# A change to a kernel

A Trainium2 kernel in raw Bass. Each change is traced through the code before it is run; then its result is given, and at the end why.

## The inputs

From the reference program:

~~~python
D_MODEL = 1024
BATCH = 1
SEQ = 512
DEPTH = 1
DEC_BATCH = 8
DEC_SEQ = 4
PAST_LEN = 4096
PAGE_SIZE = 128
D_MIX = D_MODEL
D_CONV = D_MIX // 2
CONV_GROUPS = 8
CONV_W = 3
D_MLSTM = D_MIX - D_CONV
MLSTM_HEADS = 4
MLSTM_DH = D_MLSTM // MLSTM_HEADS
MLSTM_CHUNK = 64
D_IN = 3 * D_CONV + 4 * D_MLSTM + 2 * MLSTM_HEADS
PEER_HEADS = 8
PEER_NKEYS = 128
PEER_NEXP = PEER_NKEYS * PEER_NKEYS
PEER_DKEY = 256
PEER_DHALF = PEER_DKEY // 2
PEER_TOPK = 16
PEER_BLOCK = 256
EPS = 1e-6
kernel_name = "hybrid_conv_mlstm_peer_adaln_step"
_drawn_inputs = setup_inputs
def setup_inputs(seed: int = 0) -> dict:
    key = jax.random.key(seed)
    ks = jax.random.split(key, 32)
    nrm = jax.random.normal
    f32 = jnp.float32
    D = D_MODEL
    return {
        "x_prompt": nrm(ks[0], (BATCH, SEQ, D), f32),
        "x_sample": nrm(ks[1], (DEC_BATCH, DEC_SEQ, D), f32),
        "c_prompt": nrm(ks[2], (BATCH, D), f32),
        "c_sample": nrm(ks[3], (DEC_BATCH, D), f32),
        "state_conv": 0.5 * nrm(ks[4], (DEPTH, DEC_BATCH, CONV_W - 1, D_CONV), f32),
        "state_mlstm_C": 0.1 * nrm(ks[5], (DEPTH, DEC_BATCH, MLSTM_HEADS, MLSTM_DH, MLSTM_DH), f32),
        "state_mlstm_n": 0.1 * nrm(ks[6], (DEPTH, DEC_BATCH, MLSTM_HEADS, MLSTM_DH), f32),
        "state_mlstm_m": 0.5 * nrm(ks[7], (DEPTH, DEC_BATCH, MLSTM_HEADS), f32),
        "w_mod": 0.5 * D ** -0.5 * nrm(ks[8], (DEPTH, D, 6 * D), f32),
        "b_mod": 0.02 * nrm(ks[9], (DEPTH, 6 * D), f32),
        "g_mix": 1.0 + 0.02 * nrm(ks[10], (DEPTH, D), f32),
        "w_in": D ** -0.5 * nrm(ks[11], (DEPTH, D, D_IN), f32),
        "w_conv": CONV_W ** -0.5 * nrm(ks[12], (DEPTH, CONV_W, D_CONV), f32),
        "b_i": 0.1 * nrm(ks[13], (DEPTH, MLSTM_HEADS), f32),
        "b_f": jnp.linspace(3.0, 6.0, MLSTM_HEADS, dtype=f32)[None, :] + 0.1 * nrm(ks[14], (DEPTH, MLSTM_HEADS), f32),
        "g_conv": 1.0 + 0.02 * nrm(ks[15], (DEPTH, D_CONV), f32),
        "g_mlstm": 1.0 + 0.02 * nrm(ks[16], (DEPTH, D_MLSTM), f32),
        "w_out": D_MIX ** -0.5 * nrm(ks[17], (DEPTH, D_MIX, D), f32),
        "g_ffn": 1.0 + 0.02 * nrm(ks[18], (DEPTH, D), f32),
        "w_pq": D ** -0.5 * nrm(ks[19], (DEPTH, D, PEER_HEADS * PEER_DKEY), f32),
        "sub_keys": PEER_DHALF ** -0.5 * nrm(ks[20], (DEPTH, 2, PEER_HEADS, PEER_NKEYS, PEER_DHALF), f32),
        "u_tab": D ** -0.5 * nrm(ks[21], (DEPTH, PEER_NEXP, D), f32),
        "v_tab": nrm(ks[22], (DEPTH, PEER_NEXP, D), f32),
        "g_final": 1.0 + 0.02 * nrm(ks[23], (D,), f32),
    }
def setup_inputs(seed=0):
    import zlib
    import numpy as np
    out = dict(_drawn_inputs(seed))
    spreads = {}
    factors = {'g_conv': 50.509, 'g_mlstm': 50.652, 'g_final': 25.113, 'g_ffn': 14.475}
    for name, (base, spread) in spreads.items():
        noise = np.random.default_rng([zlib.crc32(name.encode()), seed]).standard_normal(out[name].shape)
        drawn = base * np.exp(spread * noise) if base else spread * noise
        out[name] = __import__('jax').numpy.asarray(drawn.astype(out[name].dtype))
    for name, factor in factors.items():
        out[name] = (out[name] * factor).astype(out[name].dtype)
    return out
~~~

## The kernel

This version passes the check below. Parts that the changes do not touch are left out, as marked.

~~~python
from contextlib import ExitStack
import concourse.bass as bass
from concourse import mybir
F32 = mybir.dt.float32
F32R = mybir.dt.float32r
U32 = mybir.dt.uint32
ALU = mybir.AluOpType
ACT = mybir.ActivationFunctionType
AXX = mybir.AxisListType.X
P = 128
D = 1024
KT = D // P
TP = 512
NB, NL = 8, 4
TS = NB * NL
T = TP + TS
HF = T // 2
NH = 4
DH = 128
DC = 512
CT = DC // P
NSEQ = 1 + NB
# ... lines 23 to 36 stand in the diff
BIG = 1.0e30
EPS = 1e-6
VEC = {}
_at = 0
for _name, _n in (("g_mix", KT), ("g_ffn", KT), ("g_final", KT), ("g_conv", CT), ("g_mlstm", NH),
                  ("w_conv", 3 * CT), ("b_mod", 6 * KT)):
    VEC[_name] = (_at, _at + _n)
    _at += _n
NVEC = _at
# ... lines 46 to 56 left out
STEP_TOK = TB // 4
# ... lines 58 to 60 left out
NIT = 2 * P
L2_DOTS = 10
N_SHUF = 56
G_FIRST, G_SPAN = 57, 60
# ... lines 65 to 78 stand in the diff
    return [st for st in range(NSTEP) if G_FIRST + st * G_SPAN // NSTEP == n]
def sparse_until(n):
    due = NIT - 152 + min(152, (n - NCH + 1) * 13 // 10)
# ... lines 82 to 92 left out
def build(nc, a, o):
    with ExitStack() as ctx:
        base, top = 17408, 229344
        ctx.enter_context(nc.sbuf_tensor("arena", [P, (top - 16512) // 4 - 8], F32))
        def at(name, shape, offset, dt=F32):
            n = 4
            for s in shape[1:]:
                n *= s
            assert base <= offset and offset + n <= top and offset % 32 == 0, (name, offset, n)
            return nc.alloc_sbuf_tensor_at(name, shape, dt, offset=offset)
        pos = [base]
        def keep(name, shape, dt=F32):
# ... lines 105 to 107 left out
            t = at(name, shape, pos[0], dt)
            pos[0] += -(-n // 32) * 32
            return t
        xT = keep("xT", [P, KT, T])
        mod = keep("mod", [P, 6 * KT, NSEQ])
        amod = keep("amod", [P, 2, KT, NSEQ])
        vec = keep("vec", [P, NVEC])
        ident = keep("ident", [P, P])
        ones = keep("ones", [P, P])
        iota = keep("iota", [P, P])
        cmask = keep("cmask", [P, P])
        smask = keep("smask", [TS, TS])
        bmask = keep("bmask", [TS, NB])
        sel = keep("sel", [NH, NH, P])
        eps = keep("eps", [P, 1])
        idle = keep("idle", [P, 2])
        pos_ct = pos[0]
        cT = keep("cT", [P, KT, NSEQ])
        pos_sq = pos[0]
        sq = keep("sq", [P, 2, T])
        rs = keep("rs", [P, T])
        fsel = keep("fsel", [P, CT + NH, GR])
# ... lines 130 to 136 stand in the diff
        H_AT = SPL_AT + 32768
        Z_AT = H_AT + 34816
        C_AT = Z_AT + 34816
        TAIL = C_AT + 17408 + 8224 + 768
        TAIL += -TAIL % 32
        raw = at("raw", [P, RAW, KT, P], RAW_AT)
        wHi = at("wHi", [P, 2, KT, P], WS_AT, F32R)
        wLo = at("wLo", [P, 2, KT, P], WS_AT + 8192, F32R)
        assert WS_AT + 16384 <= H_AT
        hHi = at("hHi", [P, KT, T], H_AT, F32R)
        hLo = at("hLo", [P, KT, T], H_AT + 17408, F32R)
        zq = at("zq", [P, NH, T], Z_AT)
        zk = at("zk", [P, NH, T], Z_AT + 8704)
        zv = at("zv", [P, NH, T], Z_AT + 2 * 8704)
        zo = at("zo", [P, NH, T], Z_AT + 3 * 8704)
        hf = at("hf", [P, KT, T], C_AT)
        xc = at("xc", [P, CT, T], C_AT)
        bg = at("bg", [P, CT, T], C_AT + 8704)
        up = at("up", [P, CT, 2 + TP], C_AT + 17408)
        us = at("us", [P, CT, NB, 2 + NL], C_AT + 17408 + 8224)
        row_li = at("row_li", [P, T], TAIL)
        row_lf = at("row_lf", [NH, T], TAIL + 2176)
        row_t = at("row_t", [NH, T], TAIL + 2 * 2176)
        row_b = at("row_b", [NH, T], TAIL + 3 * 2176)
        row_r = at("row_r", [NH, T], TAIL + 4 * 2176)
        row_m = at("row_m", [NH, T], TAIL + 5 * 2176)
        row_z = rs[0:NH]
        small = at("small", [NH, 64], TAIL + 6 * 2176)
        gbias, m0 = small[:, 0:2], small[:, 2:10]
# ... lines 166 to 172 stand in the diff
        grp = at("grp", [GR, T], TAIL + 2176)
        erow = at("erow", [GR, T], TAIL + 2 * 2176)
        drow = at("drow", [GR, T], TAIL + 3 * 2176)
        grHi = at("grHi", [GR, T], C_AT + 17408 + 2 * 2176, F32R)
        grLo = at("grLo", [GR, T], C_AT + 17408 + 3 * 2176, F32R)
        mp = [MIX_AT]
        def mix(name, shape, dt=F32):
            n = 4
            for s in shape[1:]:
                n *= s
            t = at(name, shape, mp[0], dt)
            mp[0] += -(-n // 32) * 32
            assert mp[0] <= RAW_AT, name
            return t
        ktok = mix("ktok", [P, NH + 1, DH])
        vtok = mix("vtok", [P, NH + 1, DH])
        vw = mix("vw", [P, NH, DH + 1])
        er = mix("er", [P, EW + TS])
        vsw = mix("vsw", [TS, DH])
# ... lines 192 to 205 stand in the diff
        ix = at("ix", [P, NST, HP, PK], Z_AT + 50432, mybir.dt.uint16)
        keys = at("keys", [P, HP, NKEY], Z_AT + 53024)
        tHi = at("tHi", [P, SPL, KT, P], TAB_AT, F32R)
        tLo = at("tLo", [P, SPL, KT, P], TAB_AT + 16384, F32R)
        ug = at("ug", [P, UG, D], SPL_AT)
# ... lines 211 to 215 left out
        tab = at("tab", [P, TABS, KT, P], TAIL)
        identR = at("identR", [P, P], TAIL + 16384, F32R)
        zp = [Z_AT]
# ... lines 219 to 254 left out
        ps = ctx.enter_context(nc.psum_tensor("ps", [P, 8, 512], F32))
# ... lines 256 to 268 left out
        def sem(name):
            return ctx.enter_context(nc.semaphore(name))
        s_vec = sem("small_inputs_landed")
        s_cond = sem("conditions_landed")
        s_x = sem("x_landed")
        s_const = sem("constants_ready")
        s_raw = [sem(f"raw_landed{i}") for i in range(RAW)]
        s_silu = sem("silu_ready")
        s_sq = sem("square_ready")
        s_ssq = sem("square_added")
        s_nrm = sem("square_sum_done")
# ... lines 280 to 285 stand in the diff
        s_hhi = sem("h_hi_ready")
        s_hlo = sem("h_lo_ready")
        s_whi = sem("w_hi_ready")
        s_wlo = sem("w_lo_ready")
# ... lines 290 to 369 left out
            def link(ins):
                n[0] += 1
                ins.then_inc(s, 1)
                eng.wait_ge(s, n[0])
            return link
        def col(name, i=0):
            return vec[:, VEC[name][0] + i:VEC[name][0] + i + 1]
        def span(name):
            return vec[:, VEC[name][0]:VEC[name][1]]
        def smp(ap):
            return ap.rearrange("p k (b l) -> p k b l", l=NL)
        def over(ap, n):
            return ap.unsqueeze(len(ap.shape)).broadcast_to(list(ap.shape) + [n])
        block = ctx.enter_context(nc.Block())
# ... lines 384 to 399 stand in the diff
            p = AT_UNIT[1]
            for h in range(NH):
                until = AT_UNIT[[26, 29, 32, 35][h]]
# ... lines 403 to 405 left out
                sp.wait_ge(s_stc, h + 1)
                sp.dma_start(o["C_s"][:, h], csb[:]).then_inc(s_out, 16)
                if h + 1 < NH:
                    sp.wait_ge(s_out, 16 * (h + 1))
                    sp.dma_start(csb[:], a["C0"][:, h + 1]).then_inc(s_c0, 16)
            sp.dma_start(o["C_p"], cst[:]).then_inc(s_out, 16)
            sp.dma_start(o["n_p"], npo[:]).then_inc(s_out, 16)
            sp.dma_start(o["n_s"], nso[:]).then_inc(s_out, 16)
            sp.dma_start(o["m"], mout).then_inc(s_out, 16)
            sp.wait_ge(s_convout, 1)
            sp.dma_start(o["conv_p"], cp[:]).then_inc(s_out, 16)
            sp.dma_start(o["conv_s"], cs[:]).then_inc(s_out, 16)
            for q in range(p, AT_UNIT[U_PQ]):
                load(q)
            sp.wait_ge(s_gbc, CT + NH)
            sp.dma_start(keys[:], a["keys"]).then_inc(s_key, 16)
            for q in range(AT_UNIT[U_PQ], len(STREAM)):
                load(q)
            def table(n):
                if n >= TABS:
                    sp.wait_ge(s_tlo, n - TABS + 1)
                sp.dma_start(tab[:, n % TABS], a["tab"][n].rearrange("p (k e) -> p k e", k=KT)).then_inc(s_tab[n % TABS], 16)
            def gelu_back(c):
                if c >= 4:
                    sp.wait_ge(s_alo, c - 3)
                sp.dma_start(gin[:, c % 4], ga_dram[c]).then_inc(s_gin[c % 4], 16)
            def gates_back(q):
                if q >= 2:
                    sp.wait_ge(s_alo, 4 * (q - 1))
                sp.dma_start(gt[:, q % 2], gt_dram[q].rearrange("p b (c t) -> p b c t", c=4)).then_inc(s_gt[q % 2], 16)
            sp.wait_ge(s_out, 160)
            for n in range(NCH - 4):
                table(n)
            sp.wait_ge(s_gst2, 16 * (NTB + 1))
            for b in range(2):
                sp.wait_ge(s_gas[b], 16 * 8)
# ... lines 442 to 449 left out
            for b in range(2):
                sp.wait_ge(s_gas[b], 16 * 65)
# ... lines 452 to 460 left out
            for k in range(KT):
                sp.wait_ge(s_yo, k + 1)
                sp.dma_start(o["y"][:, k], yo[:, k]).then_inc(s_out, 16)
            sp.wait_ge(s_out, 16 * (10 + KT))
        @block.gpsimd
        def _(pool):
            link = linker(pool, s_pch)
            pool.memset(ident[:], 0.0)
            pool.memset(cmask[:], 1.0)
            pool.memset(smask[:], 1.0)
# ... lines 471 to 476 stand in the diff
            pool.affine_select(out=bsel[:], in_=bsel[:], compare_op=ALU.is_ge, fill=0.0, base=63,
# ... lines 478 to 483 stand in the diff
                               pattern=[[1, P]], channel_multiplier=-1)
            link(pool.affine_select(out=bmask[:], in_=bmask[:], compare_op=ALU.is_ge, fill=0.0, base=0,
                                    pattern=[[-NL, NB]], channel_multiplier=1))
            pool.affine_select(out=bmask[:], in_=bmask[:], compare_op=ALU.is_ge, fill=0.0, base=NL - 1,
                               pattern=[[NL, NB]], channel_multiplier=-1)
            link(pool.affine_select(out=smask[:], in_=smask[:], compare_op=ALU.is_ge, fill=0.0, base=0,
# ... lines 490 to 499 stand in the diff
            def gather(q):
                if q == 0:
                    pool.wait_ge(s_eidx, 1)
# ... lines 503 to 511 left out
        def _(pe):
            mm = nc.tensor.matmul
            def square_sum(r):
                pe.wait_ge(s_ssq, KT * (r + 1))
                for h in range(2):
                    last = mm(ps[:, 4 + h, 0:HF], ones[:], rs[:, h * HF:(h + 1) * HF], start=True, stop=True)
                last.then_inc(s_nrm, 1)
            def unit(n, free, made=None):
                pe.wait_ge(s_wlo, n + 1)
                if free:
                    pe.wait_ge(s_ev, free)
                for k in range(KT):
                    if made is not None:
                        pe.wait_ge(s_hlo, made + k + 1)
                    hi, lo = wHi[:, n % 2, k, :], wLo[:, n % 2, k, :]
                    for w, x, first, end in ((lo, hHi, k == 0, False), (hi, hHi, False, False),
                                             (hi, hLo, False, k == KT - 1)):
# ... lines 529 to 552 stand in the diff
                    for h in range(NH):
                        mm(ps[:, 6, 40 * h:40 * h + TS + NB], sel[:, h, :], small[:, 10:50], start=True, stop=True)
                    for w, src in enumerate((row_r, row_li)):
                        for i in range(NH + 1):
                            m = P if i < NH else TS
                            c = 160 + (w * (NH + 1) + i) * NH
                            last = nc.tensor.transpose(ps[0:m, 6, c:c + NH], src[0:NH, i * P:i * P + m], ident[0:NH, 0:NH])
                    last.then_inc(s_col, 1)
            def conv_unit(n):
                if n is not None:
                    unit(n, n)
            def group_sum(i):
                pe.wait_ge(s_gsq, i + 1)
                for slot, src in ((0, i), (1, CT + i)):
                    for q in range(2):
                        last = mm(ps[0:GR, q, 0:HF], fsel[:, src, :], sq[:, slot, q * HF:(q + 1) * HF],
                                  start=(slot == 0), stop=(slot == 1))
                last.then_inc(s_gst, 1)
            for h in range(NH):
                if h == 0:
                    pe.wait_ge(s_ev, U_CONV)
# ... lines 574 to 580 left out
                nc.tensor.transpose(ps[0:TS, 2, P:2 * P], zv[:, h, TP:T], ident[:]).then_inc(s_tok, 1)
                mm(ps[:, 6, :], sel[:, h, :], row_m[:, 0:TP], start=True, stop=True)
                mm(ps[:, 5, 320:320 + TS], sel[:, h, :], row_m[:, TP:T], start=True, stop=True).then_inc(s_bc, 1)
# ... lines 584 to 588 left out
                mm(ps[0:TS, 5, 256:256 + TS], zk[:, h, TP:T], zq[:, h, TP:T], start=True, stop=True).then_inc(s_sp, 1)
# ... lines 590 to 603 left out
                mm(ps[:, 2, 256:256 + TS], vtok[0:TS, NH, :], er[0:TS, EW:EW + TS], start=False, stop=True).then_inc(s_num, 1)
                if h == 0:
                    pe.wait_ge(s_mods, 1)
# ... lines 607 to 610 left out
                mm(ps[0:GR, 5, 288:288 + TS], dsel[0:TS, h, :], er[0:TS, EW:EW + TS], start=False, stop=True).then_inc(s_den, 1)
# ... lines 612 to 616 left out
                mm(ps[:, 2, 136:136 + NB], ktok[0:TS, NH, :], wsm[:], start=True, stop=True)
                for i, b in enumerate((3, 4)):
                    last = mm(ps[:, b, :], ktok[0:TS, NH, :], vsm[:, 4 * i:4 * i + 4, :], start=True, stop=True)
# ... lines 620 to 625 left out
            for i in range(CT + NH):
                if i >= 4:
                    pe.wait_ge(s_y, i - 1)
                rows = slice(0, 8) if i < CT else slice(32, GR)
                for x in (grHi, grLo):
                    for h in range(2):
                        last = mm(bcast_pair(i)[:, h], bselr[rows, i % 4, :], x[rows, h * HF:(h + 1) * HF],
                                  start=(x is grHi), stop=(x is grLo))
# ... lines 634 to 645 stand in the diff
                for i, t0 in enumerate(STILES):
                    last = mm(ps[:, b + i // 4, i % 4 * P:(i % 4 + 1) * P], qT[:, j % 2, t0:t0 + P], keys[:, j, :],
                              start=True, stop=True)
# ... lines 649 to 657 left out
            for k in range(KT):
                for x in (hHi, hLo):
                    last = mm(h_rows[:, k * P:(k + 1) * P], x[:, k, TD:T], identR[:], start=(x is hHi), stop=(x is hLo))
            last.then_inc(s_hr, 1)
            def product(n, hi_in, lo_in, bank):
# ... lines 663 to 704 left out
        def _(act):
            link = linker(act, s_ach)
            f = nc.scalar.activation
            def square(r, k):
                if r:
                    act.wait_ge(s_x1, KT * (r - 1) + k + 1)
                if k >= 2 or r:
                    act.wait_ge(s_ssq, KT * r + k - 1)
                f(sq[:, k % 2], xT[:, k], ACT.Square).then_inc(s_sq, 1)
            def rms(r):
                act.wait_ge(s_nrm, r + 1)
                f(rs[:].rearrange("p (h t) -> p h t", h=2), ps[:, 4:6, 0:HF], ACT.Sqrt, bias=eps[:], scale=1.0 / D).then_inc(s_rms, 1)
            def hi_part(n):
                if n >= NU:
                    return
                p = AT_UNIT[n]
                act.wait_ge(s_raw[p % RAW], 16 * (p // RAW + 1))
                if n >= 2:
                    act.wait_ge(s_pj, n - 1)
                nc.scalar.copy(wHi[:, n % 2], raw[:, p % RAW]).then_inc(s_whi, 1)
            def h_hi_samples(r):
                act.wait_ge(s_smp, r + 1)
                nc.scalar.copy(hHi[:, :, TP:T], hf[:, :, TP:T]).then_inc(s_hhs, 1)
            def h_hi(r, k):
                act.wait_ge(s_xn, KT * r + k + 1)
                f(hHi[:, k, 0:TP], hf[:, k, 0:TP], ACT.Identity, bias=mod[:, 3 * r * KT + k, 0:1]).then_inc(s_hhi, 1)
            def evacuate(n, out, func=ACT.Identity, scale=1.0):
                act.wait_ge(s_pj, n + 1)
                f(out.rearrange("p (h t) -> p h t", h=2), pair(n), func, scale=scale).then_inc(s_ev, 1)
# ... lines 734 to 750 stand in the diff
            for n in range(1, U_CONV):
# ... lines 752 to 757 stand in the diff
                    f(row_t[:], row_t[:], ACT.Ln, bias=1.0).then_inc(s_rowe, 1)
                if n == 9:
                    act.wait_ge(s_rows, 1)
                    f(row_t[:], row_t[:], ACT.Exp, scale=-1.0)
                    f(row_li[0:NH], row_li[0:NH], ACT.Exp)
                    f(small[:, 10:50], small[:, 10:50], ACT.Exp).then_inc(s_rowx, 1)
                if n == 14:
                    act.wait_ge(s_col, 1)
                    f(wib[:].rearrange("p h c -> p (h c)"), ps[:, 6, 0:NH * (TS + NB)], ACT.Identity)
                    rows = ps[:, 6, 160:200].rearrange("p (w i h) -> p w i h", w=2, h=NH)
                    f(rcol[:, :, 0:NH, :], rows[:, :, 0:NH, :], ACT.Identity)
                    f(rcol[0:TS, :, NH, :], rows[0:TS, :, NH, :], ACT.Identity).then_inc(s_colc, 1)
            def conv_out(n):
                if n is None:
                    return
                i, kind = (n - U_CONV) // 3, (n - U_CONV) % 3
                if kind == 1:
# ... lines 775 to 777 left out
                    f(us[:, i, :, 2:2 + NL], ps[:, 1, TP - HF:HF].rearrange("p (b l) -> p b l", l=NL),
                      ACT.Identity).then_inc(s_ev, 1)
# ... lines 780 to 789 left out
            for h in range(NH):
# ... lines 791 to 796 left out
                f(vtok[0:TS, NH, :], ps[0:TS, 2, P:2 * P], ACT.Identity).then_inc(s_tokc, 1)
# ... lines 798 to 813 left out
            nc.scalar.copy(grHi[:], grp[:]).then_inc(s_ghi, 1)
            for k in range(KT):
                act.wait_ge(s_y, k + 1)
                nc.scalar.copy(hHi[:, k], (xc if k < CT else zq)[:, k % 4]).then_inc(s_hhi, 1)
            for n in range(U_OUT, U_PQ):
                k = n - U_OUT
                evacuate(n, hf[:, k])
                if k:
# ... lines 822 to 831 stand in the diff
            def act_hi(c):
                act.wait_ge(s_a32, c + 1)
                nc.scalar.copy(actHi[c // GRP % 2][:, c % GRP], ps[:, 4 + c % 2, 0:TD]).then_inc(s_ahi, 1)
            def scores_out(j):
                act.wait_ge(s_scp, j + 1)
                b = (4 + 2 * (j % 2)) * 512
                f(sc[:, :, j, :], flat[:, b:b + NST * P].rearrange("p (i n) -> p i n", i=NST), ACT.Identity).then_inc(s_sc, 1)
            for j in range(HP):
                evacuate(U_PQ + j, qT[:, j % 2])
                hi_part(U_PQ + j + 2)
                if j:
                    scores_out(j - 1)
                if j == HP - 2:
                    act.wait_ge(s_wlo, NU)
# ... lines 846 to 850 left out
            act.sem_inc(s_gas[0], 16)
            act.sem_inc(s_gas[1], 16)
            act.sem_inc(s_gst2, 16)
            for n in range(NCH):
# ... lines 855 to 863 left out
                for st in gate_steps(n):
                    b, j = st // 4, st % 4
                    act.wait_ge(s_gmm, st + 1)
                    f(stage[:, b % 2, :, STEP_TOK * j:STEP_TOK * (j + 1)].rearrange("p c t -> p t c"),
                      ps[:, 4:6, :].rearrange("p b (t c) -> p (b t) c", c=P), ACT.Identity).then_inc(s_gev, 1)
# ... lines 869 to 891 left out
        def _(v):
# ... lines 893 to 904 left out
            def norm_tile(r, k):
                stt(hf[:, k, 0:TP], xT[:, k, 0:TP], amod[:, r, k, 0:1], rs[:, 0:TP], ALU.mult, ALU.mult).then_inc(s_xn, 1)
            def lo_tile(r, k):
                v.wait_ge(s_hhi, (2 * KT if r else 0) + k + 1)
                stt(hLo[:, k, 0:TP], hf[:, k, 0:TP], mod[:, 3 * r * KT + k, 0:1], hHi[:, k, 0:TP].bitcast(F32),
                    ALU.add, ALU.subtract).then_inc(s_hlo, 1)
            def make_h(r):
                v.wait_ge(s_rms, r + 1)
# ... lines 913 to 933 stand in the diff
            link(nc.vector.memset(fsel[:], 0.0))
            for i in range(CT):
                for q in range(2):
                    nc.vector.memset(fsel[64 * q:64 * q + 64, i, 2 * i + q:2 * i + q + 1], 1.0 / 64)
            for h in range(NH):
                nc.vector.memset(fsel[:, CT + h, 32 + h:33 + h], 1.0 / DH)
                nc.vector.memset(dsel[:, h, 32 + h:33 + h], 1.0)
            nc.vector.memset(ones[:], 1.0).then_inc(s_const, 1)
# ... lines 942 to 948 stand in the diff
                add_square(0, k)
            make_h(0)
            link(nc.vector.memset(row_z, 1.0))
# ... lines 952 to 958 left out
            link(stt(row_lf[:], row_lf[:], 0.0, row_t[:], ALU.min, ALU.subtract))
            link(nc.vector.tensor_tensor_scan(row_b[:], row_z, row_lf[:], 0.0, ALU.mult, ALU.add))
            tsc(row_z, row_z, 1.0, BIG, ALU.subtract, ALU.mult)
            link(tt(row_r[:], row_li[0:NH], row_b[:], ALU.subtract))
# ... lines 963 to 972 left out
            nc.vector.tensor_copy(mout[:, 1:NSEQ], row_t[:, TP:T].rearrange("p (b l) -> p b l", l=NL)[:, :, NL - 1])
            tsc(row_li[0:NH, 0:TP], row_r[:, 0:TP], row_m[:, TP - 1:TP], None, ALU.subtract)
            tt(row_li[0:NH, TP:T].rearrange("p (b l) -> p b l", l=NL), rsm, over(ml, NL), ALU.subtract)
            tt(wold, m0, ml, ALU.subtract)
            tt(wi.rearrange("p (b l) -> p b l", l=NL), over(m0, NL), ms, ALU.subtract).then_inc(s_rows, 1)
# ... lines 978 to 981 left out
            link(nc.vector.memset(grp[:], EPS))
            link(nc.vector.memset(grp[32:GR], 0.0))
            v.wait_ge(s_n0, 16)
# ... lines 985 to 992 stand in the diff
                v.wait_ge(s_ev, U_CONV + 3 * (i + 1))
                if i == 0:
                    v.wait_ge(s_state, 16)
                yp, ys = xc[:, i, 0:TP], xc[:, i, TP:T].rearrange("p (b l) -> p b l", l=NL)
                tt(up[:, i, 2:2 + TP], up[:, i, 2:2 + TP], yp, ALU.mult)
                link(tt(us[:, i, :, 2:2 + NL], us[:, i, :, 2:2 + NL], ys, ALU.mult))
                for j in range(3):
                    w = col("w_conv", j * CT + i)
                    if j == 0:
                        tsc(yp, up[:, i, j:j + TP], w, None, ALU.mult)
                        last = tsc(ys, us[:, i, :, j:j + NL], w, None, ALU.mult)
                    else:
                        stt(yp, up[:, i, j:j + TP], w, yp, ALU.mult, ALU.add)
# ... lines 1006 to 1008 left out
            def group_add(i):
                v.wait_ge(s_gst, i + 1)
                link(tt(gv, gv, ps[0:GR, 0:2, 0:HF], ALU.add))
                v.sem_inc(s_gacc, 1)
            for h in range(NH):
# ... lines 1014 to 1019 left out
                tsc(er[0:TS, EW:EW + TS], ps[0:TS, 5, 320:320 + TS], rcol[0:TS, 0, NH, h:h + 1], 0.0,
                    ALU.subtract, ALU.max).then_inc(s_er, 1)
# ... lines 1022 to 1028 left out
                tt(vsm[:], vsw[:].unsqueeze(1).broadcast_to([TS, NB, DH]), over(bmask[:], DH), ALU.mult).then_inc(s_vw, 1)
# ... lines 1030 to 1041 left out
                if h == NH - 1:
                    conv(h)
                    nc.vector.tensor_copy(cp[:], up[:, :, TP:TP + 2])
                    nc.vector.tensor_copy(cs[:], us[:, :, :, NL:NL + 2]).then_inc(s_convout, 1)
# ... lines 1046 to 1071 left out
            tt(grLo[:], grp[:], grHi[:].bitcast(F32), ALU.subtract).then_inc(s_glo, 1)
            def mixer_lo(k):
                v.wait_ge(s_hhi, KT + k + 1)
                tt(hLo[:, k], (xc if k < CT else zq)[:, k % 4], hHi[:, k].bitcast(F32), ALU.subtract).then_inc(s_hlo, 1)
# ... lines 1076 to 1108 left out
            def sparse(until):
                while items[0] < until:
# ... lines 1111 to 1115 left out
                        link(tt(act_s[:], act_s[:], best[:, 0, 0, :], ALU.mult))
                    (dot if q < P else row_add)(q)
                    items[0] = q + 1
# ... lines 1119 to 1124 stand in the diff
                for i in range(NST):
                    last = nc.vector.max(m16[:, i, j, 0:8], sc[:, i, j, :])
                link(last)
# ... lines 1128 to 1138 left out
            for i in range(NST):
# ... lines 1140 to 1167 left out
                tt(best[:, 0, i, :].rearrange("p (h k) -> p h k", k=PK), tcur[:], over(tcur[:, :, 0], PK),
                   ALU.subtract).then_inc(s_top, 1)
# ... lines 1170 to 1208 left out
            def one_hots(st):
                at_ = slice(STEP_TOK * st, STEP_TOK * (st + 1))
# ... lines 1211 to 1227 left out
            def act_lo(c):
                v.wait_ge(s_ahi, c + 1)
                g, k = c // GRP % 2, c % GRP
                tt(actLo[g][:, k], ps[:, 4 + c % 2, 0:TD], actHi[g][:, k].bitcast(F32), ALU.subtract).then_inc(s_alo, 1)
# ... lines 1232 to 1270 left out
            v.sem_inc(s_x1, KT)
# ... lines 1272 to 1275 left out
            for k in range(KT):
                stt(yo[:, k], xT[:, k], col("g_final", k), rs[:], ALU.mult, ALU.mult).then_inc(s_yo, 1)
def kernel(**inputs):
    import numpy as np
    import concourse.bacc as bacc
    from concourse.bass_utils import run_bass_kernel_spmd
    i = {k: np.asarray(v) for k, v in inputs.items()}
    def tiles(v):
        return v.reshape(-1, P).T
    def units(w):
        return w.reshape(KT, P, -1, P).transpose(2, 1, 0, 3)
    w_in = i["w_in"][0]
    gates = np.zeros((D, P), w_in.dtype)
    gates[:, 0:NH] = w_in[:, 3584:3588]
# ... lines 1290 to 1296 stand in the diff
        "vecs": np.concatenate([tiles(i["g_mix"][0]), tiles(i["g_ffn"][0]), tiles(i["g_final"]), tiles(i["g_conv"][0]),
                                tiles(i["g_mlstm"][0]), tiles(i["w_conv"][0].reshape(-1)), tiles(i["b_mod"][0])], axis=1),
        "rows": np.concatenate([i["b_i"].T, i["b_f"].T, i["state_mlstm_m"][0].T], axis=1),
# ... lines 1300 to 1306 stand in the diff
        "urows": i["u_tab"][0],
        "vrows": i["v_tab"][0],
    }
    outs = {"y": (P, KT, T), "conv_p": (P, CT, 2), "conv_s": (P, CT, NB, 2), "C_p": (P, NH, DH), "n_p": (P, NH),
            "C_s": (P, NH, NB, DH), "n_s": (P, NH, NB), "m": (NH, NSEQ)}
    nc = bacc.Bacc("TRN2", target_bir_lowering=False, num_devices=1)
    arrays = {k: np.ascontiguousarray(v) for k, v in arrays.items()}
    a = {k: nc.dram_tensor("in_" + k, v.shape, mybir.dt.from_np(v.dtype), kind="ExternalInput").ap() for k, v in arrays.items()}
    o = {k: nc.dram_tensor("out_" + k, s, F32, kind="ExternalOutput").ap() for k, s in outs.items()}
    build(nc, a, o)
    r = run_bass_kernel_spmd(nc, [{"in_" + k: v for k, v in arrays.items()}], core_ids=[0]).results[0]
    r = {k: np.asarray(r["out_" + k]) for k in outs}
    y = r["y"].transpose(2, 1, 0).reshape(T, D)
    return (y[:TP].reshape(1, TP, D), y[TP:].reshape(NB, NL, D),
            r["conv_p"].transpose(2, 1, 0).reshape(1, 1, 2, DC),
            r["C_p"].transpose(1, 0, 2).reshape(1, 1, NH, DH, DH),
# ... lines 1323 to 1326 left out
~~~

## The check

Each version is built for the chip and then run in the instruction-level simulator with its race detector on. The run must end, and the outputs must be finite and agree with the reference within bounds. A version can fail by a data race, a semaphore race, a deadlock, NaN or inf, wrong values, a read of memory that it has not written, or a refusal by the build. The simulator fills memory that was never written with NaN and refuses most reads of bytes that still belong to an earlier tile. The race detector takes semaphore waits and drains, with what follows from them, as order. Queue order serves between TensorE's matmuls and transposes, except in the row-tile case below; on another engine it does not order a compute instruction's write after an earlier compute instruction's read, whatever the distance. It also counts as data races, when nothing orders them, two engines on one PSUM bank and 32-partition quadrant, reads included; two matmuls from different row tiles of one tiling mode into one bank and quadrant; and two Pool instructions in which different Q7 cores both read or both write the same 16 partitions, the cores being counted from each operand's start partition. A wait on an engine's compute instruction covers its earlier compute instructions. Most reads of SBUF or PSUM bytes last written under another tensor's name are refused, padding included.

## Change 1, to the kernel above

~~~diff
--- before.py
+++ after.py
@@ -23,14 +23,15 @@
 PH, PK = 8, 16
 NKEY = 128
 HP = 2 * PH
-NMA = 2 * D // P
-NMOD = 6 * D // P
+MODS = [4, 5, 6, 7, 0, 1, 2, 3] + list(range(8, 24))
+NMA, NMS, NMOD = 8, 20, 24
+PAIR_AFTER = {n: NMA + i for i, n in enumerate((1, 2, 3, 5, 6, 7, 9, 10, 11, 13, 14, 15))}
 NQ, NC, NOUT, NPQ = 16, 12, KT, HP
 U_CONV = 1 + NQ
 U_OUT = U_CONV + NC
 U_PQ = U_OUT + NOUT
 NU = U_PQ + NPQ
-RAW = 5
+RAW = 6
 TABS = 4
 GR = 32 + NH
 LOWEST = -3.0e38
@@ -65,14 +66,17 @@
 N_GELU = NCH + 20
 AFTER_T, AFTER_S, AFTER_D, AFTER_ST = ([17, 21, 24, 27], [18, 22, 25, 28], [19, None, None, None], [20, 23, 26, None])
 def weight_stream():
-    order = [("mod", i) for i in range(NMA)] + [("unit", 0)]
-    for i in range(NQ):
-        order.append(("unit", 1 + i))
-        order += [("mod", NMA + 2 * i), ("mod", NMA + 2 * i + 1)]
-    return order + [("unit", n) for n in range(U_CONV, NU)]
+    order = [("mod", m, u) for m in range(NMA) for u in range(2)] + [("unit", 0, 0)]
+    for n in range(1, U_CONV):
+        order.append(("unit", n, 0))
+        if n in PAIR_AFTER:
+            order += [("mod", PAIR_AFTER[n], 0), ("mod", PAIR_AFTER[n], 1)]
+    order += [("unit", n, 0) for n in range(U_CONV, U_PQ + 1)]
+    order += [("mod", m, u) for m in range(NMS, NMOD) for u in range(2)]
+    return order + [("unit", n, 0) for n in range(U_PQ + 1, NU)]
 STREAM = weight_stream()
-AT_MOD = {i: p for p, (kind, i) in enumerate(STREAM) if kind == "mod"}
-AT_UNIT = {i: p for p, (kind, i) in enumerate(STREAM) if kind == "unit"}
+AT_MOD = {(i, u): p for p, (kind, i, u) in enumerate(STREAM) if kind == "mod"}
+AT_UNIT = {i: p for p, (kind, i, u) in enumerate(STREAM) if kind == "unit"}
 N_YT = NCH + 121
 S_YX = 122
 def gate_steps(n):
@@ -130,7 +134,7 @@
         dsel = keep("dsel", [P, NH, GR])
         R0 = pos[0]
         MIX_AT = R0
-        RAW_AT = R0 + 25344
+        RAW_AT = R0 + 23392
         WS_AT = RAW_AT + RAW * 4096
         TAB_AT = R0
         SPL_AT = TAB_AT + 32768
@@ -166,7 +170,6 @@
         wi = small[:, 10:10 + TS]
         wold = small[:, 42:50]
         mout = small[:, 50:59]
-        bsel = at("bsel", [8, CT, P], TAIL + 6 * 2176 + 256)
         bselr = at("bselr", [GR, NH, P], TAIL + 6 * 2176 + 256 + 2048, F32R)
         cp = at("cp", [P, CT, 2], pos_ct)
         cs = at("cs", [P, CT, NB, 2], pos_ct + 32)
@@ -192,14 +195,23 @@
         vsm = mix("vsm", [TS, NB, DH])
         csb = mix("csb", [P, NB, DH])
         cst = mix("cst", [P, NH, DH])
-        rcol = mix("rcol", [P, 2, NH + 1, NH])
         wsm = mix("wsm", [TS, NB])
         npo = mix("npo", [P, NH])
-        nso = mix("nso", [P, NH, NB])
         n0 = mix("n0", [P, NH, NB])
-        qwi = mix("qwi", [P, NH, TS])
-        qn = mix("qn", [P, NH, TS])
-        wib = mix("wib", [P, NH, TS + NB])
+        at_ = TAIL + 6 * 2176 + 256
+        wib = at("wib", [P, NH, TS + NB], at_)
+        qwi = at("qwi", [P, NH, TS], at_ + 640)
+        qn = at("qn", [P, NH, TS], at_ + 1152)
+        rcol = at("rcol", [P, 2, NH + 1, NH], at_ + 1664)
+        nso = at("nso", [P, NH, NB], at_ + 1824)
+        bsel = at("bsel", [8, CT, P], MIX_AT)
+        c2 = at("c2", [P, KT, 2 * NSEQ], MIX_AT + 2048, F32R)
+        ident2 = at("ident2", [2 * NSEQ, NSEQ], MIX_AT + 2048 + 576)
+        id2 = at("id2", [2 * NSEQ, NSEQ], Z_AT + 4096)
+        mrow = at("mrow", [NSEQ, 2, 2 * P], Z_AT)
+        mrow2 = at("mrow2", [2 * NSEQ, 2, 2 * P], pos_sq)
+        mHi = at("mHi", [P, 2, 2, KT, P], C_AT, F32R)
+        mLo = at("mLo", [P, 2, KT, P], C_AT + 16384, F32R)
         sc = at("sc", [P, NST, HP, NKEY], Z_AT)
         qT = at("qT", [P, 2, T], Z_AT + 40960)
         m16 = at("m16", [P, NST, HP, PK], Z_AT + 45312)
@@ -280,6 +292,11 @@
         s_rms = sem("rms_ready")
         s_xn = sem("x_normed")
         s_modp = sem("mod_product_done")
+        s_modr = sem("mod_rows_ready")
+        s_modt = sem("mod_rows_transposed")
+        s_mhi = sem("mod_weights_hi_ready")
+        s_mlo = sem("mod_weights_lo_ready")
+        s_c2 = sem("conditions_split")
         s_mods = sem("mod_columns_read")
         s_hhs = sem("h_hi_samples_ready")
         s_smp = sem("sample_affine_done")
@@ -384,16 +401,22 @@
         @block.sync
         def _(sp):
             sp.dma_start(cT[:], a["cT"]).then_inc(s_cond, 16)
-            sp.dma_start(xT[:], a["xT"]).then_inc(s_x, 16)
-            sp.dma_start(vec[:], a["vecs"]).then_inc(s_vec, 16)
-            sp.dma_start(small[:, 0:10], a["rows"]).then_inc(s_vec, 16)
             def load(p):
                 if p >= RAW:
-                    kind, i = STREAM[p - RAW]
-                    sp.wait_ge(s_modp if kind == "mod" else s_wlo, i + 1)
+                    kind, i, u = STREAM[p - RAW]
+                    if kind == "unit":
+                        sp.wait_ge(s_wlo, i + 1)
+                    elif NMA <= i < NMS:
+                        sp.wait_ge(s_mlo, 2 * (i - NMA) + u + 1)
+                    else:
+                        sp.wait_ge(s_modp, i + 1)
                 sp.dma_start(raw[:, p % RAW], a["w"][p]).then_inc(s_raw[p % RAW], 16)
             for p in range(AT_UNIT[1]):
                 load(p)
+                if p == 1:
+                    sp.dma_start(xT[:], a["xT"]).then_inc(s_x, 16)
+                    sp.dma_start(vec[:], a["vecs"]).then_inc(s_vec, 16)
+                    sp.dma_start(small[:, 0:10], a["rows"]).then_inc(s_vec, 16)
             sp.dma_start(us[:, :, :, 0:2], a["sconv"]).then_inc(s_state, 16)
             sp.dma_start(n0[:], a["n0"]).then_inc(s_n0, 16)
             sp.dma_start(csb[:], a["C0"][:, 0]).then_inc(s_c0, 16)
@@ -471,6 +494,7 @@
             pool.memset(bmask[:], 1.0)
             pool.iota(iota[:], [[1, P]], base=0, channel_multiplier=0, allow_small_or_imprecise_dtypes=True)
             pool.memset(bsel[:], 1.0)
+            pool.memset(id2[:], 0.0)
             link(pool.memset(sel[:], 0.0))
             link(pool.affine_select(out=bsel[:], in_=bsel[:], compare_op=ALU.is_ge, fill=0.0, base=0,
                                     pattern=[[P, CT], [1, P]], channel_multiplier=-64))
@@ -478,6 +502,9 @@
                                pattern=[[-P, CT], [-1, P]], channel_multiplier=64)
             pool.affine_select(out=ident[:], in_=ident[:], compare_op=ALU.not_equal, fill=1.0, base=0,
                                pattern=[[-1, P]], channel_multiplier=1)
+            for q in range(2):
+                link(pool.affine_select(out=id2[:], in_=id2[:], compare_op=ALU.not_equal, fill=1.0, base=-q * NSEQ,
+                                        pattern=[[-1, NSEQ]], channel_multiplier=1))
             pool.affine_select(out=sel[:], in_=sel[:], compare_op=ALU.not_equal, fill=1.0, base=0,
                                pattern=[[-1, NH], [0, P]], channel_multiplier=1)
             pool.affine_select(out=cmask[:], in_=cmask[:], compare_op=ALU.is_ge, fill=0.0, base=0,
@@ -490,10 +517,17 @@
                                     pattern=[[-NL, NB], [0, NL]], channel_multiplier=1))
             pool.affine_select(out=smask[:], in_=smask[:], compare_op=ALU.is_ge, fill=0.0, base=0,
                                pattern=[[1, TS]], channel_multiplier=-1).then_inc(s_const, 1)
-            for n in range(NU):
-                pool.wait_ge(s_whi, n + 1)
-                pool.tensor_tensor(wLo[:, n % 2], raw[:, AT_UNIT[n] % RAW], wHi[:, n % 2].bitcast(F32),
-                                   ALU.subtract).then_inc(s_wlo, 1)
+            for p, (kind, i, u) in enumerate(STREAM):
+                if kind == "unit":
+                    pool.wait_ge(s_whi, i + 1)
+                    pool.tensor_tensor(wLo[:, i % 2], raw[:, p % RAW], wHi[:, i % 2].bitcast(F32),
+                                       ALU.subtract).then_inc(s_wlo, 1)
+                elif NMA <= i < NMS:
+                    pool.wait_ge(s_mhi, 2 * (i - NMA) + u + 1)
+                    if i > NMA:
+                        pool.wait_ge(s_modp, i)
+                    pool.tensor_tensor(mLo[:, u], raw[:, p % RAW], mHi[:, i % 2, u].bitcast(F32),
+                                       ALU.subtract).then_inc(s_mlo, 1)
             def lo_part(n):
                 pool.wait_ge(s_thi, n + 1)
                 pool.tensor_tensor(tLo[:, n % SPL], tab[:, n % TABS], tHi[:, n % SPL].bitcast(F32), ALU.subtract).then_inc(s_tlo, 1)
@@ -529,24 +563,60 @@
                         for h in range(2):
                             last = mm(pair(n)[:, h], w, x[:, k, h * HF:(h + 1) * HF], start=first, stop=end)
                 last.then_inc(s_pj, 1)
-            def mod_unit(i):
-                p = AT_MOD[i]
-                pe.wait_ge(s_raw[p % RAW], 16 * (p // RAW + 1))
-                bank, c = (6, NSEQ * i) if i < NMA else (7, NSEQ * (i - NMA))
+            def mod_bank(m):
+                if m < NMA:
+                    return m % 2
+                return 4 + m % 2 if m < NMS else 6
+            def mod_rows(m):
+                p = AT_MOD[m, 0] % RAW
+                for u in range(2):
+                    q = AT_MOD[m, u]
+                    pe.wait_ge(s_raw[q % RAW], 16 * (q // RAW + 1))
+                if m >= NMS:
+                    pe.wait_ge(s_modr, m)
+                elif m >= 2:
+                    pe.wait_ge(s_modr, m - 1)
                 for k in range(KT):
-                    last = mm(ps[:, bank, c:c + NSEQ], raw[:, p % RAW, k, :], cT[:, k, :], start=(k == 0), stop=(k == KT - 1))
+                    last = mm(ps[0:NSEQ, mod_bank(m), 0:2 * P], cT[:, k, :], raw[:, p:p + 2, k, :], start=(k == 0), stop=(k == KT - 1))
                 last.then_inc(s_modp, 1)
+            def mod_rows_split(m):
+                pe.wait_ge(s_mlo, 2 * (m - NMA + 1))
+                pe.wait_ge(s_modr, m - 1)
+                for k in range(KT):
+                    for w in (mLo, mHi[:, m % 2]):
+                        last = mm(ps[0:2 * NSEQ, mod_bank(m), 0:2 * P], c2[:, k, :], w[:, :, k, :],
+                                  start=(k == 0 and w is mLo), stop=(k == KT - 1 and w is not mLo))
+                last.then_inc(s_modp, 1)
+            def mod_columns(m):
+                bank, c = (6 if m < NMA // 2 else 2, 18 * (m % 4)) if m < NMA else (7, 18 * (m - (NMA if m < NMS else NMS)))
+                pe.wait_ge(s_modr, m + 1)
+                for u in range(2):
+                    if NMA <= m < NMS:
+                        last = mm(ps[:, bank, c + NSEQ * u:c + NSEQ * (u + 1)], mrow2[:, m % 2, u * P:(u + 1) * P], ident2[:],
+                                  start=True, stop=True)
+                    else:
+                        last = mm(ps[:, bank, c + NSEQ * u:c + NSEQ * (u + 1)], mrow[:, m % 2, u * P:(u + 1) * P],
+                                  ident[0:NSEQ, 0:NSEQ], start=True, stop=True)
+                last.then_inc(s_modt, 1)
             pe.wait_ge(s_const, 2)
             pe.wait_ge(s_silu, 1)
-            for i in range(NMA):
-                mod_unit(i)
-                if i == NMA - 3:
+            for m in range(NMA):
+                mod_rows(m)
+                if m:
+                    mod_columns(m - 1)
+                if m == NMA - 3:
                     square_sum(0)
+            mod_columns(NMA - 1)
             unit(0, 0, 0)
+            pe.wait_ge(s_c2, 1)
             for n in range(1, U_CONV):
                 unit(n, max(n - 1, 0))
-                mod_unit(NMA + 2 * (n - 1))
-                mod_unit(NMA + 2 * (n - 1) + 1)
+                m = PAIR_AFTER.get(n - 1)
+                if m is not None:
+                    mod_columns(m)
+                m = PAIR_AFTER.get(n)
+                if m is not None:
+                    mod_rows_split(m)
                 if n == 13:
                     pe.wait_ge(s_rows, 1)
                     pe.wait_ge(s_rowx, 1)
@@ -634,12 +704,22 @@
                 last.then_inc(s_gbc, 1)
             for n in range(U_OUT, U_PQ):
                 unit(n, max(n - 1, U_OUT), KT if n == U_OUT else None)
+            mod_rows(NMS)
+            mod_rows(NMS + 1)
+            mod_columns(NMS)
             square_sum(1)
+            mod_rows(NMS + 2)
+            mod_columns(NMS + 1)
+            mod_rows(NMS + 3)
+            mod_columns(NMS + 2)
+            mod_columns(NMS + 3)
             def query(j):
                 n = U_PQ + j
                 unit(n, n - 1, 2 * KT if j == 0 else None)
             def key_scores(j):
                 pe.wait_ge(s_ev, U_PQ + j + 1)
+                if j == 1:
+                    pe.wait_ge(s_mods, 2)
                 if j >= 2:
                     pe.wait_ge(s_sc, j - 1)
                 b = 4 + 2 * (j % 2)
@@ -734,17 +814,41 @@
             act.sem_inc(s_gelu, 2)
             act.wait_ge(s_cond, 16)
             f(cT[:], cT[:], ACT.Silu).then_inc(s_silu, 1)
-            act.wait_ge(s_x, 16)
-            for k in range(KT):
-                square(0, k)
-            act.wait_ge(s_const, 2)
-            rms(0)
-            hi_part(0)
+            def mod_rows_out(m):
+                act.wait_ge(s_modp, m + 1)
+                if m >= 2:
+                    act.wait_ge(s_modt, m - 1)
+                rows, n = (mrow2, 2 * NSEQ) if NMA <= m < NMS else (mrow, NSEQ)
+                b = m % 2 if m < NMA else 4 + m % 2 if m < NMS else 6
+                f(rows[:, m % 2], ps[0:n, b, 0:2 * P], ACT.Identity).then_inc(s_modr, 1)
+            def mod_hi(m):
+                if m >= NMS:
+                    return
+                if m >= NMA + 2:
+                    act.wait_ge(s_modp, m - 1)
+                for u in range(2):
+                    p = AT_MOD[m, u]
+                    act.wait_ge(s_raw[p % RAW], 16 * (p // RAW + 1))
+                    nc.scalar.copy(mHi[:, m % 2, u], raw[:, p % RAW]).then_inc(s_mhi, 1)
+            for m in range(NMA):
+                mod_rows_out(m)
+                if m == 0:
+                    act.wait_ge(s_x, 16)
+                if m < KT // 2:
+                    square(0, 2 * m)
+                    square(0, 2 * m + 1)
+                if m == NMA - 3:
+                    act.wait_ge(s_const, 2)
+                    rms(0)
+                if m == NMA - 2:
+                    hi_part(0)
             h_hi_samples(0)
             for k in range(KT):
                 h_hi(0, k)
                 if k == 3:
                     hi_part(1)
+            act.wait_ge(s_hlo, KT)
+            mod_hi(NMA)
             evacuate(0, row_li[:])
             hi_part(2)
             dest = (zq, zk, zv, zo)
@@ -752,6 +856,9 @@
                 kind, i = (n - 1) // 4, (n - 1) % 4
                 evacuate(n, dest[kind][:, i], ACT.Sigmoid if kind == 3 else ACT.Identity, DH ** -0.5 if kind == 1 else 1.0)
                 hi_part(n + 2)
+                if n in PAIR_AFTER:
+                    mod_hi(PAIR_AFTER[n] + 1)
+                    mod_rows_out(PAIR_AFTER[n])
                 if n == 4:
                     act.wait_ge(s_rowa, 1)
                     link(f(row_t[:], row_t[:], ACT.Exp))
@@ -822,10 +929,16 @@
                     square(1, k - 1)
                 hi_part(n + 2)
             square(1, KT - 1)
+            mod_rows_out(NMS)
+            mod_rows_out(NMS + 1)
             rms(1)
             h_hi_samples(1)
             for k in range(KT):
                 h_hi(1, k)
+                if k == 1:
+                    mod_rows_out(NMS + 2)
+                if k == 5:
+                    mod_rows_out(NMS + 3)
             def t_hi(n):
                 act.wait_ge(s_tab[n % TABS], 16 * (n // TABS + 1))
                 nc.scalar.copy(tHi[:, n % SPL], tab[:, n % TABS]).then_inc(s_thi, 1)
@@ -913,21 +1026,27 @@
                 link(nc.vector.reciprocal(rs[:], rs[:]))
                 link(tt(hf[:, :, TP:T], xT[:, :, TP:T], rs[:, TP:T].unsqueeze(1).broadcast_to([P, KT, TS]), ALU.mult))
                 if r == 0:
-                    v.wait_ge(s_modp, NMA)
-                    mod_part(0, 2 * KT, 6)
+                    v.wait_ge(s_modt, NMA // 2)
+                    mod_part(KT, 2 * KT, 6, 0)
                     link(stt(amod[:, 0], mod[:, KT:2 * KT], 1.0, over(span("g_mix"), NSEQ), ALU.add, ALU.mult))
                 link(sample_mod(r, ALU.mult, amod[:, r, :, 1:NSEQ]))
+                if r == 0:
+                    for k in range(KT):
+                        norm_tile(r, k)
+                    v.wait_ge(s_modt, NMA)
+                    mod_part(0, KT, 2, 0)
                 sample_mod(r, ALU.add, mod[:, 3 * r * KT:(3 * r + 1) * KT, 1:NSEQ]).then_inc(s_smp, 1)
-                norm_tile(r, 0)
-                norm_tile(r, 1)
+                if r:
+                    norm_tile(r, 0)
+                    norm_tile(r, 1)
                 v.wait_ge(s_hhs, r + 1)
                 tt(hLo[:, :, TP:T], hf[:, :, TP:T], hHi[:, :, TP:T].bitcast(F32), ALU.subtract)
                 for k in range(KT):
-                    if k + 2 < KT:
+                    if r and k + 2 < KT:
                         norm_tile(r, k + 2)
                     lo_tile(r, k)
-            def mod_part(k0, k1, bank):
-                link(tt(mod[:, k0:k1], ps[:, bank, 0:(k1 - k0) * NSEQ].rearrange("p (k s) -> p k s", s=NSEQ),
+            def mod_part(k0, k1, bank, c):
+                link(tt(mod[:, k0:k1], ps[:, bank, c:c + (k1 - k0) * NSEQ].rearrange("p (k s) -> p k s", s=NSEQ),
                         over(vec[:, VEC["b_mod"][0] + k0:VEC["b_mod"][0] + k1], NSEQ), ALU.add))
             nc.vector.memset(eps[:], EPS)
             nc.vector.memset(dsel[:], 0.0)
@@ -942,7 +1061,10 @@
             v.wait_ge(s_const, 2)
             nc.vector.tensor_copy(bselr[32:GR], sel[:])
             link(nc.vector.tensor_copy(bselr[0:8], bsel[:]))
-            nc.vector.memset(up[:, :, 0:2], 0.0)
+            v.wait_ge(s_silu, 1)
+            nc.vector.tensor_copy(ident2[:], id2[:])
+            link(nc.vector.tensor_copy(c2[:, :, 0:NSEQ], cT[:]))
+            tt(c2[:, :, NSEQ:], cT[:], c2[:, :, 0:NSEQ].bitcast(F32), ALU.subtract).then_inc(s_c2, 1)
             v.wait_ge(s_x, 16)
             v.wait_ge(s_vec, 32)
             for k in range(KT):
@@ -985,8 +1107,9 @@
             v.wait_ge(s_colc, 1)
             link(tt(qwi[:], zq[:, :, TP:T], wib[:, :, 0:TS], ALU.mult))
             tt(smp(qn[:]), smp(qwi[:]), over(n0[:], NL), ALU.mult).then_inc(s_qn, 1)
-            v.wait_ge(s_modp, NMOD)
-            mod_part(2 * KT, 6 * KT, 7)
+            v.wait_ge(s_modt, NMS)
+            mod_part(2 * KT, 5 * KT, 7, 0)
+            nc.vector.memset(up[:, :, 0:2], 0.0)
             link(stt(amod[:, 1], mod[:, 4 * KT:5 * KT], 1.0, over(span("g_ffn"), NSEQ), ALU.add, ALU.mult))
             v.sem_inc(s_mods, 1)
             def conv(i):
@@ -1119,6 +1242,9 @@
                     if q == P - 1:
                         v.wait_ge(s_item, P)
                         v.sem_inc(s_as, 1)
+            v.wait_ge(s_modt, NMOD)
+            mod_part(5 * KT, 6 * KT, 7, 0)
+            v.sem_inc(s_mods, 1)
             nc.vector.tensor_copy(identR[:], ident[:]).then_inc(s_idr, 1)
             for j in range(HP):
                 v.wait_ge(s_sc, j + 1)
@@ -1290,7 +1416,7 @@
     gates[:, 32:32 + NH] = w_in[:, 3588:3592]
     conv = units(w_in[:, 0:3 * DC]).reshape(3, CT, P, KT, P)[[0, 2, 1]].transpose(1, 0, 2, 3, 4).reshape(NC, P, KT, P)
     unit = np.concatenate([units(gates), units(w_in[:, 3 * DC:3584]), conv, units(i["w_out"][0]), units(i["w_pq"][0])])
-    mods = units(i["w_mod"][0])
+    mods = units(i["w_mod"][0]).reshape(NMOD, 2, P, KT, P)[MODS]
     arrays = {
         "xT": np.concatenate([i["x_prompt"].reshape(TP, D), i["x_sample"].reshape(TS, D)]).reshape(T, KT, P).transpose(2, 1, 0),
         "cT": np.concatenate([i["c_prompt"], i["c_sample"]]).reshape(NSEQ, KT, P).transpose(2, 1, 0),
@@ -1300,7 +1426,7 @@
         "sconv": i["state_conv"][0].reshape(NB, 2, CT, P).transpose(3, 2, 0, 1),
         "C0": i["state_mlstm_C"][0].transpose(2, 1, 0, 3),
         "n0": i["state_mlstm_n"][0].transpose(2, 1, 0),
-        "w": np.stack([(mods if kind == "mod" else unit)[n] for kind, n in STREAM]),
+        "w": np.stack([mods[n, u] if kind == "mod" else unit[n] for kind, n, u in STREAM]),
         "keys": i["sub_keys"][0].transpose(3, 1, 0, 2).reshape(P, HP, NKEY),
         "tab": np.concatenate([i["u_tab"][0].reshape(NCH, P, KT, P).transpose(0, 3, 2, 1).reshape(NCH, P, D),
                                i["v_tab"][0].reshape(NCH // GRP, GRP, P, KT, P).transpose(0, 3, 2, 1, 4).reshape(NCH, P, D)]),
~~~

### Trace

1. Hunks in order.
   - Constants: `MODS`, `NMA, NMS, NMOD = 8, 20, 24`, `PAIR_AFTER`, `RAW = 6`.
   - Stream: entries become (kind, index, half); mods 20 to 23 follow unit `U_PQ`.
   - Layout: `RAW_AT` is 1952 lower; `rcol`, `nso`, `qwi`, `qn` and `wib` move to `TAIL`; `bsel`, `c2` and `ident2` go to `MIX_AT`, `id2` and `mrow` to `Z_AT`, `mrow2` to `pos_sq`, `mHi` and `mLo` to `C_AT`.
   - Semaphores: `s_modr`, `s_modt`, `s_mhi`, `s_mlo`, `s_c2`.
   - Sync: `load` has new waits; xT and vec load after p = 1.
   - Pool: builds `id2`, and makes `wLo` and `mLo` in stream order.
   - PE: `mod_rows`, `mod_rows_split`, `mod_columns`, with four late mods after `U_PQ`'s predecessors; `key_scores` waits on `s_mods`.
   - ACT: `mod_rows_out`, `mod_hi`, and their placement.
   - Vector: `make_h` order, `mod_part` with a column, `c2`, a moved `up` memset, and a last `mod_part`.
   - Host: `mods` and `w` packing.

2. Stream positions. Mods 0..7 hold 0..15 and unit 0 holds 16. Units 1..16 with 12 pairs hold 17..56, and units 17..37 hold 57..77. Mods 20..23 hold 78..85. `raw[:, p:p + 2]` takes p%6 = 0, 2, 4, 0, ... for the first eight, and 78%6=0, 80%6=2, 82%6=4, 84%6=0 for the last. No slice crosses slot 5, so the pair read is in bounds.

3. Space. The moved mix tiles total 160 + 128 + 512 + 512 + 640 = 1952, and 25344 - 1952 = 23392, so the mix area keeps its fit. `WS_AT + 16384` is R0 + 23392 + 24576 + 16384 = R0 + 64352, and `H_AT` is R0 + 65536. At `TAIL+6*2176+256`, `wib` takes 0..640, `qwi` 640..1152, `qn` 1152..1664, `rcol` 1664..1824 and `nso` 1824..1952, below `bselr` at 2048. All starts are multiples of 32. `tab` later covers this area, but `sp.wait_ge(s_out, 160)` stands after ten stores, `nso` among them.

4. Does the first phase collide in PSUM? Row products use banks 0 and 1. Columns of m = 0..3 go to bank 6, those of m = 4..7 to bank 2, and the square sum to banks 4 and 5. The vector engine reads bank 6 after `s_modt` 4, when PE has moved to bank 2, and reads bank 2 after `s_modt` 8. `MODS` starts 4, 5, 6, 7, which is columns 8..15, so `mod_part(KT, 2 * KT, 6, 0)` gets the right ones. Banks hold.

5. Do the pair waits cycle? For m = 8, `mod_hi(8)` follows `s_hlo` KT; Pool makes `mLo`; PE multiplies after unit 1. At n = 1 ACT runs `mod_hi(9)` first: it needs positions 21 and 22, freed by mod 7 (15) and unit 0 (16). Pool's `mLo` for m = 9 waits `s_modp` 9, which PE gives after m = 8. At n = 3 `mod_hi(11)` waits `s_modp` 10. The last pair, m = 19 after n = 15, has its columns at n = 16. For the late four, `mod_rows(20)` needs `s_modr` 20, `mod_rows(21)` needs 21, given by `mod_rows_out(20)`, and `mod_rows_out(22)` needs `s_modt` 21, given before `mod_rows(23)`. No cycle appears.

6. Overlays in the early phase. `mHi` (16384 bytes) lies on `hf`; ACT waits `s_hlo` KT, after the last `lo_tile`. `mLo` ends at `C_AT + 24576`, below `us` at 25632, and covers `up`, whose memset now follows `s_modt` NMS. `mrow2` lies on `sq`, whose `add_square` reads precede `s_hlo`. `id2` and `mrow` lie on `zq`; PE waits `s_c2` before unit 1 and has read `mrow` for m = 7 before unit 0. `c2` and `ident2` lie on `ktok` and `vtok`, which are filled from transposes that PE issues after n = 16. These are closed by the waits quoted.

7. Who owns the bytes of each operand of the late `mod_rows`? It reads `cT[:, k, :]` and `raw`. `raw` is covered by `s_raw`. `cT` is `keep("cT", [P, KT, NSEQ])` at `pos_ct`: 8 * 9 * 4 = 288 bytes. The kernel also has `cp = at("cp", [P, CT, 2], pos_ct)`, 32 bytes, and `cs = at("cs", [P, CT, NB, 2], pos_ct + 32)`, 4 * 8 * 2 * 4 = 256 bytes. Together they cover the 288 bytes of `cT` exactly, on all 128 partitions, and the diff leaves both where they were.

8. When are they written? In the last head, `nc.vector.tensor_copy(cp[:], up[:, :, TP:TP + 2])` and `nc.vector.tensor_copy(cs[:], ...)` run. The old code had read `cT` for all 48 mod units by n = 16, before any head. The new code calls `mod_rows(NMS)` after `for n in range(U_OUT, U_PQ)`.

9. Could the late read still precede the overwrite? The first output unit passes `made = KT`, so PE waits for `s_hlo` above KT. Those counts come from `mixer_lo`, which stands on the vector queue after the head loop with the `cp` and `cs` copies. A wait on an engine's compute instruction covers its earlier compute instructions, so the overwrite is ordered before the PE read. There is no race here; the read always meets `cp` and `cs` data. For k = 0, bytes 0..35 of `cT` hold `cp` and the start of `cs`. No printed line writes `cT` again: the only writers are the first DMA and `Silu`.

10. Which class is met? The bytes were last written under `cp` and `cs` and are read under `cT`, which the check refuses at the read, before the wrong gate columns (mod 40..47) could reach `y`. The Trainium skill does not say anything of this naming rule; the check does.

11. Remaining places. `mrow` is reused at `Z_AT` for m = 20..23, after `zq` was consumed: `s_hlo` and `s_pj` order it, and `sc` comes after PE's `mod_columns(23)`. Bank 7 is read by the vector engine before `key_scores(1)` through `s_mods` 2. The definition of `pair` and the allocations from `zp` are left out and do not bear on step 9.

12. Forecast: the stale `cT` read is certain on every schedule, and nothing earlier in program order was found to fail. The simulator should stop at the first matmul of `mod_rows(20)`.

Verdict before the run: it reads memory that it has not written, or goes out of bounds (chance of passing: 3 in 100).

### Result

The version read memory that it had not written, or went out of bounds.

~~~text
RuntimeError: Attempt to read data for sbuf tensor cT_62 (id: 20) accessed memory that's potentially conflicting with
  - cp_89 (line 106, 
~~~

## Trying a fix

Steps 7 to 10 found this: the message's `cT_62` is the tensor read by the late `mod_rows`, `cp_89` the one laid over it at `pos_ct`; the message is cut after "line 106". `cp` and `cs` need other dead bytes; `amod[:, 0]` has exactly 288 and dies with `make_h(0)`.

~~~diff
--- before.py
+++ after.py
@@ -115,4 +115,5 @@
         xT = keep("xT", [P, KT, T])
         mod = keep("mod", [P, 6 * KT, NSEQ])
+        pos_am = pos[0]
         amod = keep("amod", [P, 2, KT, NSEQ])
         vec = keep("vec", [P, NVEC])
@@ -126,5 +127,4 @@
         eps = keep("eps", [P, 1])
         idle = keep("idle", [P, 2])
-        pos_ct = pos[0]
         cT = keep("cT", [P, KT, NSEQ])
         pos_sq = pos[0]
@@ -172,6 +172,6 @@
         mout = small[:, 50:59]
         bselr = at("bselr", [GR, NH, P], TAIL + 6 * 2176 + 256 + 2048, F32R)
-        cp = at("cp", [P, CT, 2], pos_ct)
-        cs = at("cs", [P, CT, NB, 2], pos_ct + 32)
+        cp = at("cp", [P, CT, 2], pos_am)
+        cs = at("cs", [P, CT, NB, 2], pos_am + 32)
         grp = at("grp", [GR, T], TAIL + 2176)
         erow = at("erow", [GR, T], TAIL + 2 * 2176)
@@ -928,7 +928,9 @@
                 if k:
                     square(1, k - 1)
-                hi_part(n + 2)
+                if n + 2 <= U_PQ:
+                    hi_part(n + 2)
             square(1, KT - 1)
             mod_rows_out(NMS)
+            hi_part(U_PQ + 1)
             mod_rows_out(NMS + 1)
             rms(1)
~~~

`cT` keeps its bytes; `amod[:, 1]` starts at 288, and no space is added. A hidden deadlock is mended too: at n = 36 `hi_part(38)` needs position 86, whose load waits for `s_modp` 22; `mod_rows(21)` needs `s_modr` 21 from the later `mod_rows_out(20)`. The call now follows that. Position 83 needs only `s_wlo` 38, so the loads go on. The risk left is in unprinted uses of `amod` or of banks 6 and 7. Chance of passing: 83 in 100.

The patched version passed the check.

The run confirms the patched version as a whole, simulated and not run on a chip. The patch cures the `cT` overlay and keeps the late mods. The `hi_part` hunk was never tested alone, so the deadlock stands on the recount. That `amod[:, 0]` "dies with `make_h(0)`" rests partly on left-out lines. ACT now splits unit 38 between two row copies; after `mod_rows_out(NMS + 1)` would serve too.

## Why change 1 failed

The rule that decides the case is the check's: most reads of bytes last written under another name are refused, the matmul's read of `cT` among them. In the passing kernel all 48 mod units had read `cT` by n = 16, before any head wrote `cp` or `cs`. By the code, a chip would compute the rows of mod 20 from convolution state and then hang on the second fault, before `mod_rows(21)`; with only that fault mended, mods 21 to 23 would come from the same wrong bytes.

The second fault, not run alone, has its own rule: an engine must not wait for a load whose slot is freed only by work that waits for a later instruction of that same engine. The refused read comes first, since `mod_rows(20)` needs only `s_modr` 20 and the loads of positions 78 and 79, none of which waits for `mod_rows_out(20)`.

The trace in hindsight. Steps 7 to 9 decided it, and their bytes and order recount correctly. Step 5 is false: "No cycle appears." It followed the row and column semaphores but not the raw slots of the late four: with RAW = 6, position 86 reuses the slot of position 80, mod 21. At n = 36 ACT waits for that load before it issues `mod_rows_out(20)`. The patched version does not have this cycle. The first result confirms the `cT` overlay; it does not exercise the cycle, and the second shows only that both hunks together pass. Step 6 rests partly on left-out lines for the filling of `ktok` and `vtok`, and step 11 on whatever consumers of `zq` stand in left-out lines, beside the printed ones.

To carry over. When a change moves a computation later, check every operand for tensors placed over it by offset since its old last read. Then trace each reused load slot against the order of the waiting engine's own queue.
